# A change to a kernel

A Trainium2 kernel in raw Bass. Each change is traced through the code before it is run; then its result is given, and at the end why.

## The inputs

From the reference program:

~~~python
D_MODEL = 1024
BATCH = 1
SEQ = 256
DEPTH = 2
N_MIXERS = 3
GDN_DK = 128
GDN_DV = 128
GDN_HEADS = D_MODEL // GDN_DK
GDN_CONV = 4
GDN_CHUNK = 64
GDN_QK = GDN_HEADS * GDN_DK
GDN_V = GDN_HEADS * GDN_DV
GDN_IN = 2 * GDN_QK + 2 * GDN_V + 2 * GDN_HEADS
MOBA_DH = 128
MOBA_HEADS = D_MODEL // MOBA_DH
MOBA_BLOCK = 256
MOBA_TOPK = 3
MOBA_QBLOCK = 16
ROPE_THETA = 500000.0
ROPE_DIMS = MOBA_DH // 4
RET_DK = 256
RET_DV = 512
RET_HEADS = D_MODEL // RET_DK
RET_CHUNK = 128
XPOS_BASE = 10000.0
D_FF = ((8 * D_MODEL + 3 * 256 - 1) // (3 * 256)) * 256
DEEPNORM_ALPHA = (2 * DEPTH) ** 0.25
DEEPNORM_BETA = (8 * DEPTH) ** -0.25
LN_EPS = 1e-5
NORM_EPS = 1e-6
NEG_INF = -1e30
F32 = jnp.float32
DEPTH_2 = 1
GRID_W = 64
CTX_LEN = 256
FF_HALF = 2816
F_GROUPS = 4
F_GROUP_DIM = 128
F_WIDTH = F_GROUPS * F_GROUP_DIM
M_HEADS = 4
M_HEAD_DIM = 256
M_WIDTH = M_HEADS * M_HEAD_DIM
CONV_K = 3
CHUNK = 128
N_ADA = 9
EPS = 1e-6
COL_F = 0
COL_Q = COL_F + F_WIDTH
def setup_inputs(seed=0):
    out = dict(first_inputs(seed))
    for name, value in second_inputs(seed + 1).items():
        if name != "x":
            out[name + "_2"] = value
    return out
def setup_inputs(seed=0):
    import zlib
    import numpy as np
    out = dict(_drawn_inputs(seed))
    spreads = {}
    factors = {'a_norm_g': 21.558, 'conv_b_2': 40.029, 'head_g_2': 4.151}
    for name, (base, spread) in spreads.items():
        noise = np.random.default_rng([zlib.crc32(name.encode()), seed]).standard_normal(out[name].shape)
        drawn = base * np.exp(spread * noise) if base else spread * noise
        out[name] = jnp.asarray(drawn.astype(out[name].dtype))
    for name, factor in factors.items():
        out[name] = (out[name] * factor).astype(out[name].dtype)
    return out
~~~

## The kernel

This version passes the check below. Parts that the changes do not touch are left out, as marked.

~~~python
from contextlib import ExitStack
import numpy as np
import concourse.bass as bass
from concourse import mybir
F32 = mybir.dt.float32
F32R = mybir.dt.float32r
ALU = mybir.AluOpType
ACT = mybir.ActivationFunctionType
AX = mybir.AxisListType.X
P = 128
T = 256
TT = T // P
D = 1024
KD = D // P
FF = 2816
KF = FF // P
# ... lines 17 to 19 left out
CC = 256
CHUNK = KD * CC
RING = 3
G_HEADS = 8
G_CHUNK = 64
M_HEADS = 4
MD = 256
# ... lines 27 to 49 left out
COL_F, COL_Q, COL_K, COL_V, COL_O, COL_GATES = 0, 512, 1536, 2560, 3584, 4608
# ... lines 51 to 84 left out
    for name, (at, width) in TABLES.items():
# ... lines 86 to 91 left out
class Segment:
    def __init__(self, name, n, kind, src, k=KD, evicted=None):
        self.name, self.n, self.kind, self.src, self.k = name, n, kind, src, k
        self.evicted = evicted
        self.cut, self.bank, self.before = [0] * n, [0] * n, 0
def walk(q, body):
    for j in range(q.n):
        body(j, q.cut[j], q.bank[j])
def wait_from(eng, sem, value):
    if not isinstance(value, int) or value > 0:
        eng.wait_ge(sem, value)
def build(nc, A, out):
# ... lines 104 to 110 left out
    ah = sb("ah", [P, KD, T], F32R)
    al = sb("al", [P, KD, T], F32R)
    x0 = sb("x0", [P, TT, D])
    x1 = sb("x1", [P, TT, D])
    gb = sb("gb", [P, 2, D])
# ... lines 116 to 123 left out
    def at(name, kb, shape, dt=F32):
        size = int(np.prod(shape[1:])) * 4
        assert kb * 1024 + size <= ARENA * 1024, name
        return nc.alloc_sbuf_tensor_at(name, shape, dt, offset=base + int(kb * 1024))
# ... lines 128 to 132 left out
    xn = at("xn", 66, [P, TT, D])
    tadd = at("tadd", 74, [P, 2, 512])
    ps = [ctx.enter_context(nc.psum_tensor(f"ps{n}", [P, 512], F32)) for n in range(8)]
    def bank(n, a):
        return ps[n][:, :].rearrange("p (a b) -> p a b", a=a)
# ... lines 138 to 144 left out
    def S(name, value=None):
        old, ended = TAKES_OVER.get(name, (name, 0))
        if old not in sems:
            sems[old] = ctx.enter_context(nc.semaphore(old))
        return sems[old] if value is None else (sems[old], value + ended)
    def columns(w, off=0):
        v = w.rearrange("(k p) n -> p k n", p=P)
        def src(j, slot):
            dst = raw[:, slot, :].rearrange("p (k n) -> p k n", k=KD)
# ... lines 154 to 156 left out
    def gate_up(w):
        v = w.rearrange("(k p) n -> p k n", p=P)
        def src(j, slot):
            dst = raw[:, slot, :].rearrange("p (k h n) -> p k h n", k=KD, h=2)
            for h in range(2):
                yield dst[:, :, h, :], v[:, :, bass.ds(j * P + h * FF, P)]
        return src
    def rows(w):
        v = w.rearrange("(k p) n -> p k n", p=P)
        def src(j, slot):
            dst = raw[:, slot, :].rearrange("p (k n) -> p k n", k=2)
            for h in range(2):
                yield dst[:, h:h + 1, :], v[:, bass.ds(j * 2 + h, 1), :]
        return src
    def columns4(w):
        v = w.rearrange("(k p) n -> p k n", p=P)
        def src(j, slot):
            dst = raw[:, slot, 0:4 * CC].rearrange("p (k n) -> p k n", k=4)
# ... lines 175 to 177 left out
    def ada_columns(w):
        v = w.rearrange("(k p) n -> p k n", p=P)
        def src(j, slot):
            dst = raw[:, slot, :].rearrange("p (k n) -> p k n", k=2)
# ... lines 182 to 185 left out
    w_in = A["w_in_2"][0]
    segs = {}
    order = [
# ... lines 189 to 191 left out
        Segment("up0", KF, "B", gate_up(A["f_w13"][0]), evicted="hid"),
        Segment("down0", KF // 2, "W2", rows(A["f_w2"][0])),
        Segment("m_qkv", 12, "A", columns(A["b_w_qkv"][0]), evicted="taken_a"),
        Segment("m_out", 4, "A", columns(A["b_w_out"][0]), evicted="taken_d"),
        Segment("up1", KF, "B", gate_up(A["f_w13"][1]), evicted="hid"),
        Segment("down1", KF // 2, "W2", rows(A["f_w2"][1])),
        Segment("up2", KF, "B", gate_up(A["w13_a_2"][0]), evicted="hid"),
        Segment("down2", KF // 2, "W2", rows(A["w2_a_2"][0])),
        Segment("c_k", 4, "B", columns(w_in, COL_K), evicted="taken_a"),
        Segment("c_v", 4, "A", columns(w_in, COL_V), evicted="taken_d"),
        Segment("up3", KF, "B", gate_up(A["w13_a_2"][0]), evicted="hid"),
        Segment("down3", KF // 2, "W2", rows(A["w2_a_2"][0])),
        Segment("l_k", 4, "B", columns(w_in, COL_K), evicted="taken_a"),
        Segment("l_v", 4, "A", columns(w_in, COL_V), evicted="taken_d"),
        Segment("l_q", 4, "B", columns(w_in, COL_Q), evicted="taken_a"),
        Segment("l_f", 2, "B", columns(w_in, COL_F), evicted="taken_a"),
        Segment("l_o", 4, "B", columns(w_in, COL_O), evicted="taken_a"),
        Segment("l_br", 8, "B", columns(w_in, COL_BR), evicted="taken_a"),
        Segment("four", 4, "B", columns4(A["w_four_2"][0]), k=4, evicted="taken_d"),
        Segment("mproj", 4, "B", columns(A["w_mproj_2"][0]), evicted="taken_d"),
# ... lines 212 to 216 left out
        segs[q.name] = q
# ... lines 218 to 221 left out
        q.cut[j] = c
# ... lines 223 to 238 left out
    def used(name, j):
        return S("used", segs[name].cut[j] + 1)
    def load_stream(sp):
        for r, (q, j) in enumerate(LOADS):
# ... lines 243 to 248 left out
            for dst, src in q.src(j, r % RING):
                sp.dma_start(dst, src).then_inc(S(f"landed{r % RING}"), 16)
    def cut_hi(act, c):
# ... lines 252 to 254 left out
        wait_from(act, *S("used", c - RING + 1))
        act.copy(whi[:, c % RING, :], raw[:, r % RING, :]).then_inc(S("hi_ready"), 1)
    def cut_lo(dve, c):
# ... lines 258 to 260 left out
        dve.tensor_tensor(wlo[:, c % RING, :], raw[:, r % RING, :], whi[:, c % RING, :].bitcast(F32),
                          ALU.subtract).then_inc(S("lo_ready"), 1)
    def cut_ahead(eng, c):
        if c + RING < len(CUTS):
            if eng is nc.scalar:
                cut_hi(eng, c + RING)
            else:
                cut_lo(eng, c + RING)
# ... lines 269 to 274 left out
    def products(pe, out_ap, pairs):
        last = None
        n = len(pairs)
# ... lines 278 to 284 stand in the diff
            slot = c % RING
            if q.kind == "W2":
                w = [p[:, slot, :].rearrange("p (k n) -> p k n", k=2) for p in (whi, wlo)]
                for kk in range(2):
                    k = 2 * j + kk
                    for tt in range(TT):
                        cols_ = slice(tt * P, tt * P + P)
                        for h in range(2):
                            n = slice(512 * h, 512 * h + 512)
                            for i, (x, y) in enumerate([(xh, w[0]), (xh, w[1]), (xl, w[0])]):
                                last = pe.matmul(ps[4 + 2 * tt + h][:, :], x[:, k, cols_], y[:, kk, n],
# ... lines 296 to 301 stand in the diff
            wl = wlo[:, slot, 0:q.k * CC].rearrange("p (k n) -> p k n", k=q.k)
            for f in range(2):
                pairs = []
                for k in range(q.k):
                    cols_ = slice(f * P, f * P + P)
                    if q.kind == "B":
                        pairs += [(wh[:, k, cols_], xh[:, k, :]), (wh[:, k, cols_], xl[:, k, :]),
                                  (wl[:, k, cols_], xh[:, k, :])]
                    else:
                        pairs += [(xh[:, k, cols_], wh[:, k, :]), (xh[:, k, cols_], wl[:, k, :]),
# ... lines 312 to 317 stand in the diff
    half_neg = sm(32)
    a_log, dt_bias = sm(8), sm(8)
    gate_bias = sm(16)
    two = lambda v, n: v.rearrange("(r c) -> r c", c=P)[0:n]
    b_in = A["b_in_2"][0]
# ... lines 323 to 348 left out
    def load_params(act):
        act.dma_start(table[:, :], A["table"]).then_inc(S("tables_in"), 16)
        act.dma_start(x0[:, :, :], A["x"][0].rearrange("(t p) d -> p t d", p=P)).then_inc(S("x_in"), 16)
# ... lines 352 to 355 left out
        act.dma_start(a_log, A["a_a_log"].broadcast_to([P, 8])).then_inc(S("params_in"), 16)
        act.dma_start(dt_bias, A["a_dt_bias"].broadcast_to([P, 8])).then_inc(S("params_in"), 16)
# ... lines 358 to 362 left out
    def params_pe(pe):
        pe.wait_ge(*S("tables_in", 16))
        pe.wait_ge(*S("params_in", 16 * N_PARAM_DMA))
        for g in range(4):
            n = GROUP_ROWS[g]
            last = pe.transpose(ps[3][:, g * P:g * P + n], prow[0:n, g, :], ident[0:n, 0:n])
        last.then_inc(S("cols_ps"), 1)
    def params_act(act):
        act.wait_ge(*S("cols_ps", 1))
        for g in range(4):
# ... lines 373 to 379 stand in the diff
                pe.wait_ge(*S("rows_ready", 2 * (n - 1) + tt + 1))
# ... lines 381 to 387 stand in the diff
        tt, kh = b // 2, b % 2
        return buf[:, 4 * kh:4 * kh + 4, tt * P:tt * P + P]
    def turn_act(act, n, last_of=None):
        for b in range(4):
            if n:
                act.wait_ge(*S("shifted", 4 * (n - 1) + b + 1))
                src = tadd[:, b % 2, :].rearrange("p (a b) -> p a b", a=4)
            else:
                act.wait_ge(*S("turned", b + 1))
                src = bank(4 + b, 4)
            if last_of:
                act.wait_ge(*used(last_of, segs[last_of].n - 1))
            act.copy(feat(ah, b), src).then_inc(S("act_hi"), 1)
    def turn_dve(dve, n, scale=None):
        def lo(b):
            dve.wait_ge(*S("act_hi", 4 * n + b + 1))
            src = tadd[:, b % 2, :].rearrange("p (a b) -> p a b", a=4) if n else bank(4 + b, 4)
            dve.tensor_tensor(feat(al, b), src, feat(ah, b).bitcast(F32), ALU.subtract)\
               .then_inc(S("act_lo"), 1)
        for b in range(4):
            if n:
                if b >= 2:
                    lo(b - 2)
                dve.wait_ge(*S("turned", 4 * n + b + 1))
# ... lines 412 to 418 stand in the diff
            lo(2)
            lo(3)
    def turn_pool(pool, n, shift):
        for b in range(4):
            pool.wait_ge(*S("scaled", 4 * (n - 1) + b + 1))
            v = tadd[:, b % 2, :].rearrange("p (a b) -> p a b", a=4)
            pool.tensor_tensor(v, v, shift(4 * (b % 2)).unsqueeze(2).to_broadcast([P, 4, P]),
                               ALU.add).then_inc(S("shifted"), 1)
# ... lines 427 to 429 left out
    def ln_sums_of_banks(dve, n, q):
        dve.wait_ge(*used(q.name, q.n - 1))
        dve.wait_ge(*S("ln_done", 2 * n))
        for tt in range(TT):
            for h in range(2):
# ... lines 435 to 438 left out
                dve.bn_stats(bn[:, tt, h, :], x0[:, tt, c]).then_inc(S("ln_stats"), 1)
# ... lines 440 to 442 left out
    def ln_sums_of_chunks(dve, n, q):
        for j in range(q.n):
            c = q.cut[j]
            cc = slice(CC * j, CC * j + CC)
            dve.wait_ge(*S("used", c + 1))
            wait_from(dve, *S("ln_done", 2 * n))
# ... lines 449 to 451 left out
            for tt in range(TT):
                dve.bn_stats(bn[:, tt, j, :], x0[:, tt, cc]).then_inc(S("lnc_stats"), 1)
# ... lines 454 to 475 left out
    def ln_affine_pool(pool, n, sem, count):
        for tt in range(TT):
# ... lines 478 to 482 left out
            pool.tensor_tensor(x0[:, tt, :], x0[:, tt, :], gb[:, 1, :], ALU.add)\
                .then_inc(S("ln_done"), 1)
    def ln_rows_load(act, n, g, b):
        if n:
            act.wait_ge(*S("ln_done", 2 * n))
        else:
            act.wait_ge(*S("ada_cols", ADA_PARTS))
        act.dma_start(gb[:, 0, :], g.broadcast_to([P, D])).then_inc(S("gb_in"), 16)
        act.dma_start(gb[:, 1, :], b.broadcast_to([P, D])).then_inc(S("gb_in"), 16)
    fh = at("fh", 0, [P, KF, T], F32R)
# ... lines 493 to 529 stand in the diff
            dve.tensor_tensor(f_act[:, j % RING, :], ps[b][:, T:2 * T], f_sig[:, j % RING, :], ALU.mult)\
               .then_inc(S("hid"), 1)
# ... lines 532 to 541 stand in the diff
    conv_y = at("conv_y", 61, [P, RING, 2 * T])
# ... lines 543 to 571 left out
    def over(mask):
        return mask.unsqueeze(1).to_broadcast([P, HG, P])
    def per_head(c):
        return c.unsqueeze(2).to_broadcast([P, HG, P])
    def small_weight_load(act, n, w, off):
        act.dma_start(g_raw[:, :, :], w.rearrange("(k p) n -> p k n", p=P)[:, :, off:off + 16])\
           .then_inc(S("gates_in"), 16)
    def small_weight_cut(dve, n):
        dve.wait_ge(*S("gates_in", 16 * (n + 1)))
        dve.tensor_copy(swh[:, :, :], g_raw[:, :, :]).then_inc(S("gates_cut"), 1)
# ... lines 582 to 589 stand in the diff
            for k in range(KD):
                pairs += [(ah[:, k, c], swh[:, k, :]), (ah[:, k, c], swl[:, k, :]),
                          (al[:, k, c], swh[:, k, :])]
            last = products(pe, ps[out_bank][:, 16 * tt:16 * tt + 16], pairs)
        last.then_inc(S("gates_ps"), 1)
    def gdn_in_pe(pe):
        pe.wait_ge(*S("act_lo", 4))
# ... lines 597 to 599 left out
    def gdn_in_act(act):
# ... lines 601 to 606 left out
        def body(j, c, b):
            act.wait_ge(*S("used", c + 1))
# ... lines 609 to 618 left out
        def body_z(j, c, b):
            act.wait_ge(*S("used", c + 1))
# ... lines 621 to 1057 left out
    def att_in_act(act):
        q = segs["m_qkv"]
        def body(j, c, b):
            act.wait_ge(*S("used", c + 1))
            if j >= 8:
                dst = a_v[:, :, CC * (j - 8):CC * (j - 8) + CC]
            else:
                dst = a_qk[:, :, bass.ds(j * CC, CC)]
# ... lines 1066 to 1128 left out
    def att_act(act):
# ... lines 1130 to 1134 left out
        def out_parts(h):
            act.wait_ge(*S("att_o", h + 1))
            wait_from(act, *S("o_lo", h - 1))
            act.copy(a_o[:, h % 2, :], ps[h % 2][:, 0:T]).then_inc(S("o_copy"), 1)
            act.wait_ge(*S("o_copy", h + 1))
            act.copy(ah[:, h, :], a_o[:, h % 2, :]).then_inc(S("o_hi"), 1)
        for h in range(8):
# ... lines 1142 to 1148 left out
            act.copy(a_pt[:, h % 2, :], ps[6 + h % 2][:, 0:384]).then_inc(S("pt"), 1)
# ... lines 1150 to 1224 left out
    def ada_row_act(act, part):
        act.wait_ge(*S("ada_used", 4 * part + 4))
        wait_from(act, *S("ada_cols", part - 1))
        act.copy(ada_row[:, part % 2, :], ada_bank(part)[:, 0:256]).then_inc(S("ada_row"), 1)
    def ada_sum_dve(dve, part):
        dve.wait_ge(*S("ada_cols", part + 1))
        dst = ada[:, 8 * part:8 * part + 8, :].rearrange("p (i f) w -> p f i w", f=2)
# ... lines 1232 to 1235 left out
    def mods_dve(dve):
        dve.wait_ge(*S("ada", ADA_PARTS))
        for i, (w, scale, _, g) in enumerate(MODS):
            dve.scalar_tensor_tensor(mod_g[:, i, :], ada[:, 8 * scale:8 * scale + 8, w], 1.0,
                                     col("norm_g", 8 * g, 8), ALU.add, ALU.mult).then_inc(S("mods"), 1)
# ... lines 1241 to 1246 stand in the diff
            .then_inc(S("ctx_in"), 16)
    def mod_scale(i):
        return lambda k: mod_g[:, i, k:k + 4]
# ... lines 1250 to 1279 stand in the diff
        act.wait_ge(*used(q.name, q.n - 1))
        for tt in range(TT):
            for h in range(2):
                act.activation(xn[:, tt, 512 * h:512 * h + 512], y(tt, h), ACT.Square,
                               accum_out=res_ss[:, tt, h:h + 1]).then_inc(S("res_sq"), 1)
    def res_pool(pool, n, x, w):
# ... lines 1286 to 1288 left out
        pool.tensor_scalar(res_rn, res_rn, 1.0 / D, EPS, ALU.mult, ALU.add).then_inc(S("res_a"), 1)
        pool.wait_ge(*S("res_a", 2 * n + 2))
        pool.tensor_tensor(res_rn, res_rn, half_neg[:, 0:2], ALU.pow).then_inc(S("res_rn"), 1)
        for tt in range(TT):
            pool.wait_ge(*S("res_scaled", 4 * n + 2 * tt + 2))
            pool.tensor_tensor(x[:, tt, :], x[:, tt, :], xn[:, tt, :], ALU.add).then_inc(S("res"), 1)
    def res_dve(dve, n, y):
        dve.wait_ge(*S("res_rn", n + 1))
        dve.wait_ge(*S("gate_row", 2 * n + 2))
        for tt in range(TT):
            for h in range(2):
                dve.scalar_tensor_tensor(xn[:, tt, 512 * h:512 * h + 512], y(tt, h),
# ... lines 1301 to 1306 stand in the diff
               .then_inc(S("rms_sq"), 1)
    def rms_pool(pool, n):
        for tt in range(TT):
            c = rms_ss[:, tt:tt + 1]
            pool.wait_ge(*S("rms_sq", 2 * n + tt + 1))
            pool.tensor_scalar(c, c, 1.0 / D, EPS, ALU.mult, ALU.add).then_inc(S("rms_mean"), 1)
            pool.wait_ge(*S("rms_mean", 2 * n + tt + 1))
            pool.tensor_tensor(c, c, half_neg[:, 0:1], ALU.pow).then_inc(S("rms_rn"), 1)
    def rms_dve(dve, n, x):
        for tt in range(TT):
            dve.wait_ge(*S("rms_rn", 2 * n + tt + 1))
            dve.tensor_scalar(xn[:, tt, :], x[:, tt, :], rms_ss[:, tt:tt + 1], None, ALU.mult)\
               .then_inc(S("rows_ready"), 1)
    def ffn_banks(tt, h):
        return ps[4 + 2 * tt + h][:, :]
    NH, W1 = M_HEADS, MD + 1
    kt = at("kt", 0, [P, KD, T])
    k_tok = at("k_tok", 8, [P, TT, D])
    v_aug = at("v_aug", 16, [P, TT, NH, W1])
# ... lines 1326 to 1339 stand in the diff
    m_state = sm(6).rearrange("p (d n) -> p d n", d=2)
    m_nlast, m_dec = (sm(4).rearrange("p (d n) -> p d n", d=2) for _ in range(2))
# ... lines 1342 to 1344 left out
    m_decb = m_cols[:, 64:80].rearrange("p (d n h) -> p d n h", d=2, n=2)
    m_den = sm(4)
# ... lines 1347 to 1353 stand in the diff
            slot = j % RING
            act.activation(dst[:, 2 * j:2 * j + 2, :].rearrange("p a t -> p (a t)"),
                           tap_y[:, slot, :], ACT.Silu).then_inc(S("conv3"), 1)
        for j in range(q.n):
            c = q.cut[j]
            slot, b = j % RING, q.bank[j]
            act.wait_ge(*S("used", c + 1))
            wait_from(act, *S("taps3", 6 * (4 * n + j - RING) + 6))
            for f in range(2):
                act.activation(tap_x[:, slot, T * f:T * f + T], ps[b][:, T * f:T * f + T],
                               ACT.Identity, bias=col("b_in", IN_COL[name] + 2 * j + f))\
                   .then_inc(S("tap_in" if f == 0 else "taken_a"), 1)
# ... lines 1366 to 1373 stand in the diff
            slot, i0 = j % RING, 6 * (4 * n + j)
            dve.wait_ge(*evicted(name, j))
            dve.wait_ge(*S("tap_in", 4 * n + j + 1))
            wait_from(dve, *S("conv3", 4 * n + j - RING + 1))
            k = TAP_COL[name] + 2 * j
            x = [tap_x[:, slot, T * f:T * f + T] for f in range(2)]
            y = [tap_y[:, slot, T * f:T * f + T] for f in range(2)]
            for f in range(2):
                dve.tensor_scalar(y[f], x[f], col("conv_w", 16 + k + f), col("conv_b", k + f),
                                  ALU.mult, ALU.add).then_inc(S("taps3"), 1)
            for f in range(2):
                dve.wait_ge(*S("taps3", i0 + f + 1))
                dve.scalar_tensor_tensor(y[f][:, 1:T], x[f][:, 0:T - 1], col("conv_w", k + f),
                                         y[f][:, 1:T], ALU.mult, ALU.add).then_inc(S("taps3"), 1)
            for f in range(2):
                dve.wait_ge(*S("taps3", i0 + f + 3))
# ... lines 1390 to 1395 stand in the diff
        for j in range(q.n):
            c = q.cut[j]
            dve.wait_ge(*S("used", c + 1))
            dve.tensor_tensor(v_aug[:, :, j, 0:MD], bank(q.bank[j], 2),
                              gb[:, 1, CC * j:CC * j + CC].unsqueeze(1).to_broadcast([P, TT, CC]),
                              ALU.add).then_inc(S("taken_d"), 1)
            cut_ahead(dve, c)
# ... lines 1403 to 1409 stand in the diff
        f = m_gate[:, :, :, 1, :]
        dve.tensor_scalar(m_mx, f, -1.0, 0.0, ALU.mult, ALU.max).then_inc(S("m_soft"), 1)
# ... lines 1412 to 1421 left out
    def tile_of(d, p):
# ... lines 1423 to 1429 stand in the diff
                pe.matmul(ps[4 + d][0:4, tt * P:tt * P + P], m_gate[:, tt, d, 0, :], ident,
# ... lines 1431 to 1436 left out
    def m_rows_dve(dve, n):
# ... lines 1438 to 1447 left out
        for p in range(2):
# ... lines 1449 to 1458 left out
            for d in range(2):
# ... lines 1460 to 1463 left out
                dve.tensor_tensor(m_state[0:4, d, p + 1:p + 2], last, m_rows[0:4, d, T + at_:T + at_ + 1],
                                  ALU.subtract).then_inc(S("m_next"), 1)
# ... lines 1466 to 1481 left out
        else:
            dve.tensor_copy(m_cols[:, 64:80], ps[6][:, 64:80]).then_inc(S("m_cols0"), 1)
            src = ps[6][:, 0:64].rearrange("p (d t c h) -> p (d t) c h", d=2, t=2, c=4)
            dst = m_cols[:, 0:64].rearrange("p (d t c h) -> p (d t) c h", d=2, t=2, c=4)
            dve.tensor_copy(dst[:, :, 0:2, :], src[:, :, 0:2, :]).then_inc(S("m_cols"), 1)
    def m_rows_act(act, n):
        act.wait_ge(*S("m_ddiff", n + 1))
        act.activation(m_dec[0:4, :, :], m_dec[0:4, :, :], ACT.Exp).then_inc(S("m_dec"), 1)
        for p in range(2):
            for d in range(2):
                at_ = tile_of(d, p) * P
                c = slice(at_, at_ + P)
                act.activation(m_wk[0:4, d, c], m_rows[0:4, d, c], ACT.Exp,
                               bias=m_nlast[0:4, d, p:p + 1]).then_inc(S("m_wk"), 1)
# ... lines 1496 to 1502 left out
    def m_cols_pe(pe, n):
        pe.wait_ge(*S("m_wk", 4 * n + 4))
# ... lines 1505 to 1517 left out
    def k_tok_pe(pe, n):
        for b in range(4):
            tt, kh = b // 2, b % 2
            pe.wait_ge(*S("conv3", 4 if n == 0 else 8))
            wait_from(pe, *S("k_tok", 4 * n + b - 1 if b > 1 else 0))
# ... lines 1523 to 1528 stand in the diff
    def k_tok_act(act, n):
        for b in range(4):
# ... lines 1531 to 1534 left out
            act.mul(k_tok[:, tt, 512 * kh:512 * kh + 512], ps[(3, 7)[b % 2]][:, :], MD ** -0.5)\
               .then_inc(S("k_tok"), 1)
    UPDATES = [(0, d, p, h) for p in range(2) for d in range(2) for h in range(NH)] + \
              [(1, d, 0, h) for d in range(2) for h in range(NH)]
    def update_pe(pe, u):
# ... lines 1540 to 1542 left out
        pe.wait_ge(*evicted(("c_v", "l_v")[n], 3))
        pe.wait_ge(*S("ones_col", 1))
# ... lines 1545 to 1550 left out
        last.then_inc(S("cell_ps"), 1)
    def update_act(act, u):
# ... lines 1553 to 1555 left out
        act.wait_ge(*S("k_tok", 4 * n + 4))
        wait_from(act, *S("cell_ps", u - 1))
        act.activation(kw[u % 2][:, :], k_tok[:, tt, h * MD:h * MD + MD], ACT.Copy,
                       scale=m_col[:, d, tt, 1, h:h + 1]).then_inc(S("kw"), 1)
    def update_dve(dve, u):
        n, d, p, h = UPDATES[u]
        dve.wait_ge(*S("cell_ps", u + 1))
# ... lines 1563 to 1571 left out
    def pass_pe(pe, s):
# ... lines 1573 to 1578 left out
        if s == 0:
            pe.wait_ge(*S("k_tok", 8))
# ... lines 1581 to 1628 left out
    def pass_dve(dve, s):
# ... lines 1630 to 1633 left out
        if s < 2:
            dve.wait_ge(*S("gate_ps", 4))
# ... lines 1636 to 1641 left out
        for h in range(NH):
# ... lines 1643 to 1646 left out
            dve.tensor_tensor(nq, nq, ps[1][:, 0:W1], ALU.add).then_inc(S("num"), 1)
# ... lines 1648 to 1652 left out
            dve.tensor_tensor(den, den, nq[:, MD:W1], ALU.max).then_inc(S("hden"), 1)
# ... lines 1654 to 1678 left out
    hmh, hml = at("hmh", 0, [P, KD, T], F32R), at("hml", 8, [P, KD, T], F32R)
# ... lines 1680 to 1683 left out
    def lat_in_act(act):
        for name, dst, func, b0 in (("l_f", xft, ACT.Identity, ("b_in", 0)),
# ... lines 1686 to 1688 left out
            for j in range(q.n):
                c = q.cut[j]
                act.wait_ge(*S("used", c + 1))
# ... lines 1692 to 1698 left out
    def head_norm_pool(pool):
# ... lines 1700 to 1705 left out
        pool.tensor_scalar(h_rn, h_rn, 1.0 / MD, EPS, ALU.mult, ALU.add).then_inc(S("hmean"), 1)
# ... lines 1707 to 1720 left out
    def merge_pe(pe):
# ... lines 1722 to 1742 left out
        for b in range(4):
            tt, kh = b // 2, b % 2
            pe.wait_ge(*S("hnorm", 1))
            for k in range(4):
                f = 4 * kh + k
                last = pe.transpose(ps[4 + b][:, k * P:k * P + P],
                                    hsum[:, tt, f // 2, (f % 2) * P:(f % 2) * P + P], ident)
            last.then_inc(S("hm_ps"), 1)
# ... lines 1751 to 1757 stand in the diff
        for half in range(2):
            for tt in range(TT):
                act.wait_ge(*S("zf_ps", 2 * half + tt + 1))
                wait_from(act, *S("yf_ps", half))
                act.copy(zf[:, tt, :, :].rearrange("p a b -> p (a b)"), ps[tt][:, :])\
                   .then_inc(S("zf"), 1)
            act.wait_ge(*S("yf_ps", half + 1))
            act.copy(yfh[:, 2 * half:2 * half + 2, :], bank(2, 2)).then_inc(S("yf"), 1)
        for b in range(4):
            act.wait_ge(*S("hm", b + 1))
            act.copy(feat(hmh, b), hm_tmp(b)).then_inc(S("hm_hi"), 1)
        skip_cuts(act, "four")
        q = segs["mproj"]
        for j in range(q.n):
            c = q.cut[j]
            act.wait_ge(*S("y_sum", j + 1))
# ... lines 1774 to 1779 stand in the diff
            act.wait_ge(*S("used", c + 1))
            act.copy(y_mix[:, :, CC * j:CC * j + CC], bank(q.bank[j], 2)).then_inc(S("taken_a"), 1)
            cut_ahead(act, c)
# ... lines 1783 to 1785 left out
    def merge_dve(dve):
# ... lines 1787 to 1807 left out
        for j in range(q.n):
            c = q.cut[j]
            dve.wait_ge(*S("used", c + 1))
# ... lines 1811 to 1814 left out
        for j in range(q.n):
            c = q.cut[j]
            y = sig_b[:, 8 + 2 * j:10 + 2 * j, :]
            dve.wait_ge(*S("used", c + 1))
            dve.tensor_tensor(y, bank(q.bank[j], 2), y, ALU.mult).then_inc(S("taken_d"), 1)
            dve.wait_ge(*evicted("mproj", j))
# ... lines 1821 to 1823 left out
            dve.tensor_tensor(al[:, 2 * j:2 * j + 2, :], y, ah[:, 2 * j:2 * j + 2, :].bitcast(F32),
                              ALU.subtract).then_inc(S("y_lo"), 1)
# ... lines 1826 to 1839 left out
    def _(pe):
# ... lines 1841 to 1850 left out
        pe.wait_ge(*S("act_lo", 8))
        ffn_pe(pe, 0)
        turn_pe(pe, 2, xn)
        att_in_pe(pe)
        att_pe(pe)
        pe.wait_ge(*S("o_lo", 8))
# ... lines 1857 to 1882 stand in the diff
        m_rows_pe(pe, 1)
# ... lines 1884 to 1888 left out
        pe.wait_ge(*S("num", 16))
# ... lines 1890 to 1899 stand in the diff
        small_weight_load(act, 0, A["a_w_in"][0], 4096)
        start_cuts(act)
        params_act(act)
        turn_act(act, 0)
# ... lines 1904 to 1913 left out
        turn_act(act, 2, "up0")
        att_in_act(act)
        att_act(act)
# ... lines 1917 to 1947 stand in the diff
        conv_act(act, "l_q", qt)
# ... lines 1949 to 1953 left out
        act.dma_start(tokt[:, :, :, :].rearrange("p a b c -> p (a b c)"), A["tok"])\
# ... lines 1955 to 1966 stand in the diff
            act.dma_start(out[tt * P:tt * P + P, :], x0[:, tt, :]).then_inc(S("out_done"), 16)
        act.wait_ge(*S("out_done", 32))
    @block.vector
    def _(dve):
# ... lines 1971 to 1984 left out
        turn_dve(dve, 2, scale_of("ln2_g", 0))
        att_in_dve(dve)
        att_dve(dve)
# ... lines 1988 to 2015 stand in the diff
        conv_dve(dve, "l_q")
# ... lines 2017 to 2029 left out
    def _(pool):
# ... lines 2031 to 2041 left out
        turn_pool(pool, 2, scale_of("ln2_b", 0))
        ln_affine_pool(pool, 1, "rows_ready", 2)
# ... lines 2044 to 2065 stand in the diff
        gate_rows_pool(pool, 2)
        res_pool(pool, 2, x0, 0)
        rms_pool(pool, 4)
        turn_pool(pool, 8, mod_shift(4))
# ... lines 2070 to 2072 left out
def kernel(**inputs):
# ... lines 2074 to 2079 left out
    A = {name: nc.dram_tensor("in_" + name, v.shape, F32, kind="ExternalInput").ap()
# ... lines 2081 to 2085 left out
~~~

## The check

Each version is built for the chip and then run in the instruction-level simulator with its race detector on. The run must end, and the outputs must be finite and agree with the reference within bounds. A version can fail by a data race, a semaphore race, a deadlock, NaN or inf, wrong values, a read of memory that it has not written, or a refusal by the build. The simulator fills memory that was never written with NaN and refuses most reads of bytes that still belong to an earlier tile. The race detector takes semaphore waits and drains, with what follows from them, as order. Queue order serves between TensorE's matmuls and transposes, except in the row-tile case below; on another engine it does not order a compute instruction's write after an earlier compute instruction's read, whatever the distance. It also counts as data races, when nothing orders them, two engines on one PSUM bank and 32-partition quadrant, reads included; two matmuls from different row tiles of one tiling mode into one bank and quadrant; and two Pool instructions in which different Q7 cores both read or both write the same 16 partitions, the cores being counted from each operand's start partition. A wait on an engine's compute instruction covers its earlier compute instructions. Most reads of SBUF or PSUM bytes last written under another tensor's name are refused, padding included.

## Change 1, to the kernel above

~~~diff
--- before.py
+++ after.py
@@ -278,7 +278,7 @@
         for i, (a, b) in enumerate(pairs):
             last = pe.matmul(out_ap, a, b, start=(i == 0), stop=(i == n - 1))
         return last
-    def stream_pe(pe, name, xh, xl):
+    def stream_pe(pe, name, xh, xl, more=lambda j: None):
         q = segs[name]
         def body(j, c, b):
             pe.wait_ge(*S("lo_ready", c + 1))
@@ -296,6 +296,7 @@
                                                  start=(k == 0 and i == 0),
                                                  stop=(k == KF - 1 and i == 2))
                 last.then_inc(S("used"), 1)
+                more(j)
                 return
             bank_free(pe, q, j)
             wh = whi[:, slot, 0:q.k * CC].rearrange("p (k n) -> p k n", k=q.k)
@@ -312,6 +313,7 @@
                                   (xl[:, k, cols_], wh[:, k, :])]
                 last = products(pe, ps[b][:, f * CC:f * CC + CC], pairs)
             last.then_inc(S("used"), 1)
+            more(j)
         walk(q, body)
     ident, ones = tab("ident"), tab("ones")
     eps_col = sm(1)
@@ -373,7 +375,9 @@
             n = GROUP_ROWS[g]
             last = act.copy(cols[:, g, 0:n], ps[3][:, g * P:g * P + n])
             last.then_inc(S("cols_ready"), 1)
+    TURN_BANK = (4, 4, 4, 4, 0, 0, 0, 4, 4)
     def turn_pe(pe, n, src):
+        bank0 = TURN_BANK[n]
         for b in range(4):
             tt, kh = b // 2, b % 2
             if n:
@@ -381,7 +385,7 @@
             else:
                 pe.wait_ge(*S("x_in", 16))
             for k in range(4):
-                last = pe.transpose(ps[4 + b][:, k * P:k * P + P],
+                last = pe.transpose(ps[bank0 + b][:, k * P:k * P + P],
                                     src[:, tt, (4 * kh + k) * P:(4 * kh + k + 1) * P], ident)
             last.then_inc(S("turned"), 1)
     def feat(buf, b):
@@ -412,7 +416,7 @@
                 dve.wait_ge(*S("act_lo", 4 * n + b - 1 if b >= 2 else 4 * n))
                 g = scale(4 * (b % 2)).unsqueeze(2).to_broadcast([P, 4, P])
                 dve.tensor_tensor(tadd[:, b % 2, :].rearrange("p (a b) -> p a b", a=4),
-                                  bank(4 + b, 4), g, ALU.mult).then_inc(S("scaled"), 1)
+                                  bank(TURN_BANK[n] + b, 4), g, ALU.mult).then_inc(S("scaled"), 1)
             else:
                 lo(b)
         if n:
@@ -493,37 +497,45 @@
     fl = at("fl", 22, [P, KF, T], F32R)
     f_sig = at("f_sig", 44, [P, RING, T])
     f_act = at("f_act", 74, [P, RING, T])
-    def ffn_pe(pe, n, gate=None):
-        stream_pe(pe, f"up{n}", ah, al)
-        if gate is not None:
-            gate_rows_pe(pe, gate)
+    UP_AT, DOWN_AT, GATE_AT = 5, 3, (9, 13)
+    def ffn_pe(pe, n, gate=None, down_turn=None):
+        def up_more(j):
+            if gate is not None and j in GATE_AT:
+                gate_rows_pe(pe, gate, GATE_AT.index(j))
+        def down_more(j):
+            if down_turn and j == DOWN_AT:
+                turn_pe(pe, down_turn, xn)
+        stream_pe(pe, f"up{n}", ah, al, up_more)
         pe.wait_ge(*S("hid_lo", KF * (n + 1)))
-        stream_pe(pe, f"down{n}", fh, fl)
-    def ffn_act(act, n, gate=None):
+        stream_pe(pe, f"down{n}", fh, fl, down_more)
+    def ffn_act(act, n, gate=None, up_work=None, down_work=None):
         q = segs[f"up{n}"]
         def hi(j):
             act.wait_ge(*S("hid", j + (KF * n + 1)))
-            act.copy(fh[:, j, :], f_act[:, j % RING, :])\
-               .then_inc(S("hid_hi"), 1)
+            act.copy(fh[:, j, :], f_act[:, j % RING, :]).then_inc(S("hid_hi"), 1)
         def body(j, c, b):
             act.wait_ge(*S("used", c + 1))
             act.activation(f_sig[:, j % RING, :], ps[b][:, 0:T], ACT.Silu).then_inc(S("silu"), 1)
             if j:
                 hi(j - 1)
             cut_ahead(act, c)
+            if gate is not None and j in GATE_AT:
+                gate_rows_act(act, gate, GATE_AT.index(j))
+            if up_work and j == UP_AT:
+                up_work(act)
         walk(q, body)
         hi(KF - 1)
-        if gate is not None:
-            gate_rows_act(act, gate)
-        q = segs[f"down{n}"]
-        walk(q, lambda j, c, b: cut_ahead(act, c))
-    def ffn_dve(dve, n):
+        def down(j, c, b):
+            cut_ahead(act, c)
+            if down_work and j == DOWN_AT:
+                down_work(act)
+        walk(segs[f"down{n}"], down)
+    def ffn_dve(dve, n, up_work=None, down_work=None):
         q = segs[f"up{n}"]
         def lo(j):
             dve.wait_ge(*S("hid_hi", j + (KF * n + 1)))
-            row = fh[:, j, :]
             dve.tensor_tensor(fl[:, j, :], f_act[:, j % RING, :],
-                              row.bitcast(F32), ALU.subtract).then_inc(S("hid_lo"), 1)
+                              fh[:, j, :].bitcast(F32), ALU.subtract).then_inc(S("hid_lo"), 1)
         def body(j, c, b):
             dve.wait_ge(*S("silu", j + (KF * n + 1)))
             wait_from(dve, *S("hid_lo", j + (KF * n - RING + 1)))
@@ -532,10 +544,15 @@
             if j:
                 lo(j - 1)
             cut_ahead(dve, c)
+            if up_work and j == UP_AT:
+                up_work(dve)
         walk(q, body)
         lo(KF - 1)
-        q = segs[f"down{n}"]
-        walk(q, lambda j, c, b: cut_ahead(dve, c))
+        def down(j, c, b):
+            cut_ahead(dve, c)
+            if down_work and j == DOWN_AT:
+                down_work(dve)
+        walk(segs[f"down{n}"], down)
     HG = 4
     qkv = at("qkv", 0, [P, 24, T])
     gz = at("gz", 24, [P, 8, T])
@@ -582,8 +599,12 @@
         dve.wait_ge(*S("gates_cut", 2 * n + 1))
         dve.tensor_tensor(swl[:, :, :], g_raw[:, :, :], swh[:, :, :].bitcast(F32), ALU.subtract)\
            .then_inc(S("gates_cut"), 1)
-    def gates_pe(pe, n, out_bank, free_sem=None, free=0):
+    def gates_pe(pe, n, out_bank):
         pe.wait_ge(*S("gates_cut", min(2 * n + 2, 4)))
+        if n == 1:
+            pe.wait_ge(*S("gate_row", 4))
+        if n == 2:
+            pe.wait_ge(*S("k_tok", 4))
         for tt in range(TT):
             pairs = []
             c = slice(tt * P, tt * P + P)
@@ -1241,6 +1262,9 @@
         for i, (w, gate, g, factor) in enumerate(GATES):
             dve.scalar_tensor_tensor(gate_c[:, i, :], ada[:, 8 * gate:8 * gate + 8, w], factor,
                                      col("norm_g", 8 * g, 8), ALU.mult, ALU.mult).then_inc(S("mods"), 1)
+    def ones_pool(pool):
+        pool.wait_ge(*used("down3", segs["down3"].n - 1))
+        pool.memset(v_aug[:, :, :, MD:W1], 1.0).then_inc(S("ones_col"), 1)
     def ctx_load(pool):
         pool.wait_ge(*S("st", 8))
         pool.dma_start(x1[:, :, :], A["ctx_2"][0].rearrange("(t p) d -> p t d", p=P))\
@@ -1250,30 +1274,32 @@
     def mod_shift(i):
         w, _, shift, _ = MODS[i]
         return lambda k: ada[:, 8 * shift + k:8 * shift + k + 4, w]
+    g_diag = at("g_diag", 53, [P, D])
+    def gate_diag(n, h):
+        buf = g_diag[:, :] if n < 2 else xn[:, 0, :]
+        return buf[:, 512 * h:512 * h + 512]
     def gate_rows_pool(pool, n):
         pool.wait_ge(*S("mods", 9))
-        pool.wait_ge(*S("act_lo", 4 * (n_turns(n) + 1)))
         if n == 2:
             pool.wait_ge(*S("hm_lo", 4))
+        if n == 3:
+            pool.wait_ge(*S("act_lo", 36))
         for h in range(2):
-            pool.tensor_tensor(xn[:, 0, 512 * h:512 * h + 512].rearrange("p (a b) -> p a b", a=4), over(ident),
+            wait_from(pool, *S("gate_ps", 2 * n))
+            pool.tensor_tensor(gate_diag(n, h).rearrange("p (a b) -> p a b", a=4), over(ident),
                                per_head(gate_c[:, n, 4 * h:4 * h + 4]), ALU.mult)\
                 .then_inc(S("gate_diag"), 1)
-    def n_turns(n):
-        return (4, 6, 7, 8)[n]
-    def gate_rows_pe(pe, n):
-        for h in range(2):
-            pe.wait_ge(*S("gate_diag", 2 * n + h + 1))
-            wait_from(pe, *S("gate_row", 2 * n + h))
-            pe.matmul(ps[3][:, :], ones, xn[:, 0, 512 * h:512 * h + 512], start=True, stop=True)\
-                .then_inc(S("gate_ps"), 1)
-    def gate_rows_act(act, n):
-        for h in range(2):
-            act.wait_ge(*S("gate_ps", 2 * n + h + 1))
-            if n == 0:
-                act.wait_ge(*S("ln_done", 8))
-            wait_from(act, *S("res_scaled", 4 * n))
-            act.copy(gb[:, 0, 512 * h:512 * h + 512], ps[3][:, :]).then_inc(S("gate_row"), 1)
+    def gate_rows_pe(pe, n, h):
+        pe.wait_ge(*S("gate_diag", 2 * n + h + 1))
+        wait_from(pe, *S("gate_row", 2 * n + h))
+        pe.matmul(ps[3][:, :], ones, gate_diag(n, h), start=True, stop=True)\
+            .then_inc(S("gate_ps"), 1)
+    def gate_rows_act(act, n, h):
+        act.wait_ge(*S("gate_ps", 2 * n + h + 1))
+        if n == 0:
+            act.wait_ge(*S("ln_done", 8))
+        wait_from(act, *S("res_scaled", 4 * n))
+        act.copy(gb[:, 0, 512 * h:512 * h + 512], ps[3][:, :]).then_inc(S("gate_row"), 1)
     res_ss = sm(4).rearrange("p (t h) -> p t h", t=2)
     res_rn, rms_ss = sm(2), sm(2)
     def res_act(act, n, y, q):
@@ -1301,6 +1327,9 @@
                                          res_rn[:, tt:tt + 1], gb[:, 0, 512 * h:512 * h + 512],
                                          ALU.mult, ALU.mult).then_inc(S("res_scaled"), 1)
     def rms_act(act, n, x, sem, count, step=1):
+        if n == 0:
+            act.wait_ge(*S("ln_done", 6))
+            act.wait_ge(*S("turned", 16))
         for tt in range(TT):
             act.wait_ge(*S(sem, count + step * tt))
             act.activation(xn[:, tt, :], x[:, tt, :], ACT.Square, accum_out=rms_ss[:, tt:tt + 1])\
@@ -1326,14 +1355,14 @@
     qt = at("qt", 25.125, [P, KD, T])
     hsum = at("hsum", 33.125, [P, TT, NH, MD])
     tap_x = at("tap_x", 41.125, [P, RING, 2 * T])
-    tap_y = at("tap_y", 67, [P, RING, 2 * T])
+    tap_y = at("tap_y", 33.125, [P, RING, 2 * T])
     kw = [at(f"kw{i}", (24.0625, 65.375)[i], [P, MD]) for i in range(2)]
     cell = at("cell", 47.125, [P, 2, NH, 2, W1])
     m_rows = at("m_rows", 41.125, [P, 2, 512])
     m_cm = at("m_cm", 45.125, [P, 2, 256])
     m_a = at("m_a", 67, [P, 2, 256])
     m_em = at("m_em", 69, [P, 2, 256])
-    m_wk = at("m_wk", 71, [P, 2, 256])
+    m_wk = at("m_wk", 39.125, [P, 2, 256])
     m_nq = at("m_nq", 63.25, [P, 2, W1])
     m_gate = sm(32).rearrange("p (t d c h) -> p t d c h", t=2, d=2, c=2)
     m_sp, m_mx = (sm(16).rearrange("p (t d h) -> p t d h", t=2, d=2) for _ in range(2))
@@ -1347,7 +1376,7 @@
     CONVS = {"c_k": 0, "l_k": 1, "l_q": 2}
     IN_COL = {"c_k": 12, "l_k": 12, "l_q": 4}
     TAP_COL = {"c_k": 8, "l_k": 8, "l_q": 0}
-    def conv_act(act, name, dst):
+    def conv_act(act, name, dst, more=lambda j: None):
         q, n = segs[name], CONVS[name]
         def silu(j):
             act.wait_ge(*S("taps3", 6 * (4 * n + j) + 6))
@@ -1366,8 +1395,9 @@
             if j:
                 silu(j - 1)
             cut_ahead(act, c)
+            more(j)
         silu(q.n - 1)
-    def conv_dve(dve, name):
+    def conv_dve(dve, name, more=lambda j: None):
         q, n = segs[name], CONVS[name]
         for j in range(q.n):
             c = q.cut[j]
@@ -1390,6 +1420,7 @@
                 dve.scalar_tensor_tensor(y[f][:, 0:T - 1], x[f][:, 1:T], col("conv_w", 32 + k + f),
                                          y[f][:, 0:T - 1], ALU.mult, ALU.add).then_inc(S("taps3"), 1)
             cut_ahead(dve, c)
+            more(j)
     def values_dve(dve, name):
         q = segs[name]
         dve.wait_ge(*S("vrow_in", 16))
@@ -1403,7 +1434,7 @@
     def m_gates_dve(dve, n):
         dve.wait_ge(*S("gates_ps", n + 2))
         flat_g = m_gate.rearrange("p t d c h -> p t (d c h)")
-        dve.tensor_tensor(flat_g, ps[7][:, 0:32].rearrange("p (t c) -> p t c", t=2),
+        dve.tensor_tensor(flat_g, ps[3][:, 0:32].rearrange("p (t c) -> p t c", t=2),
                           gate_bias.unsqueeze(1).to_broadcast([P, 2, 16]), ALU.add)\
            .then_inc(S("m_gate"), 1)
         dve.wait_ge(*S("m_gate", n + 1))
@@ -1423,7 +1454,7 @@
         return p if d == 0 else 1 - p
     def m_rows_pe(pe, n):
         pe.wait_ge(*S("m_soft", 4 * n + 4))
-        pe.wait_ge(*S("act_lo", 4 * (6 + 2 * n)))
+        pe.wait_ge(*S("scaled", 4 * 7))
         for d in range(2):
             u = tab("uf" if d == 0 else "ub")
             for tt in range(TT):
@@ -1523,6 +1554,8 @@
             dst = ps[(3, 7)[b % 2]]
             if b < 2:
                 pe.wait_ge(*S("m_gate", n + 1))
+            if n == 0 and b == 1:
+                pe.wait_ge(*S("scaled", 4 * 7))
             for k in range(4):
                 last = pe.transpose(dst[:, k * P:k * P + P], kt[:, 4 * kh + k, tt * P:tt * P + P], ident)
             last.then_inc(S("k_tok_ps"), 1)
@@ -1751,7 +1784,7 @@
         pe.wait_ge(*S("yf_lo", 2))
         stream_pe(pe, "four", yfh, yfl)
         pe.wait_ge(*S("hm_lo", 4))
-        stream_pe(pe, "mproj", hmh, hml)
+        stream_pe(pe, "mproj", hmh, hml, lambda j: gate_rows_pe(pe, 2, j - 2) if j >= 2 else None)
         pe.wait_ge(*S("y_lo", 4))
         stream_pe(pe, "w_out", ah, al)
     def merge_act(act):
@@ -1774,6 +1807,8 @@
             act.copy(ah[:, 2 * j:2 * j + 2, :], sig_b[:, 8 + 2 * j:10 + 2 * j, :])\
                .then_inc(S("y_hi"), 1)
             cut_ahead(act, c)
+            if j >= 2:
+                gate_rows_act(act, 2, j - 2)
         q = segs["w_out"]
         for j in range(q.n):
             c = q.cut[j]
@@ -1857,26 +1892,24 @@
         stream_pe(pe, "m_out", ah, al)
         turn_pe(pe, 3, xn)
         pe.wait_ge(*S("act_lo", 16))
-        ffn_pe(pe, 1)
-        turn_pe(pe, 4, xn)
+        ffn_pe(pe, 1, down_turn=4)
         pe.wait_ge(*S("act_lo", 20))
-        ffn_pe(pe, 2, 0)
-        turn_pe(pe, 5, xn)
+        ffn_pe(pe, 2, gate=0, down_turn=5)
         pe.wait_ge(*S("act_lo", 24))
-        gates_pe(pe, 1, 7)
+        ffn_pe(pe, 3, gate=1, down_turn=6)
+        pe.wait_ge(*S("act_lo", 28))
+        gates_pe(pe, 1, 3)
         stream_pe(pe, "c_k", ah, al)
         stream_pe(pe, "c_v", ah, al)
+        pe.wait_ge(*S("res_scaled", 8))
+        turn_pe(pe, 7, xn)
         k_tok_pe(pe, 0)
         m_rows_pe(pe, 0)
         m_cols_pe(pe, 0)
         for u in range(16):
             update_pe(pe, u)
-        turn_pe(pe, 6, xn)
-        pe.wait_ge(*S("act_lo", 28))
-        ffn_pe(pe, 3, 1)
-        turn_pe(pe, 7, xn)
         pe.wait_ge(*S("act_lo", 32))
-        gates_pe(pe, 2, 7)
+        gates_pe(pe, 2, 3)
         for name in ("l_k", "l_v", "l_q"):
             stream_pe(pe, name, ah, al)
         k_tok_pe(pe, 1)
@@ -1890,10 +1923,9 @@
         for name in ("l_f", "l_o", "l_br"):
             stream_pe(pe, name, ah, al)
         merge_pe(pe)
-        gate_rows_pe(pe, 2)
         turn_pe(pe, 8, xn)
         pe.wait_ge(*S("act_lo", 36))
-        ffn_pe(pe, 4, 3)
+        ffn_pe(pe, 4, gate=3)
     @block.scalar
     def _(act):
         load_params(act)
@@ -1917,31 +1949,27 @@
         ln_rows_load(act, 2, A["ln1_g"][1:2], A["ln1_b"][1:2])
         skip_cuts(act, "m_out")
         turn_act(act, 3, "m_out")
-        ffn_act(act, 1)
+        ffn_act(act, 1, up_work=lambda e: rms_act(e, 0, x1, "ctx_in", 16, 0),
+                down_work=lambda e: turn_act(e, 4, "up1"))
         ln_rows_load(act, 3, A["ln2_g"][1:2], A["ln2_b"][1:2])
-        act.wait_ge(*S("ln_done", 8))
-        act.dma_start(gb[:, 1, :], A["b_in_2"][:, COL_V:COL_V + D].broadcast_to([P, D]))\
-           .then_inc(S("vrow_in"), 16)
-        small_weight_load(act, 1, w_in, COL_GATES)
-        rms_act(act, 0, x1, "ctx_in", 16, 0)
-        turn_act(act, 4, "up1")
-        ffn_act(act, 2, 0)
+        def second_rows(e):
+            rms_act(e, 1, x0, "ln_done", 7)
+            e.dma_start(gb[:, 1, :], A["b_in_2"][:, COL_V:COL_V + D].broadcast_to([P, D]))\
+             .then_inc(S("vrow_in"), 16)
+            small_weight_load(e, 1, w_in, COL_GATES)
+        ffn_act(act, 2, gate=0, up_work=second_rows, down_work=lambda e: turn_act(e, 5, "up2"))
         res_act(act, 0, ffn_banks, segs["down2"])
-        rms_act(act, 1, x1, "res", 1)
-        turn_act(act, 5, "up2")
+        ffn_act(act, 3, gate=1, up_work=lambda e: rms_act(e, 2, x1, "res", 1),
+                down_work=lambda e: turn_act(e, 6, "up3"))
+        res_act(act, 1, ffn_banks, segs["down3"])
         m_gates_act(act, 0)
-        conv_act(act, "c_k", kt)
+        conv_act(act, "c_k", kt, lambda j: rms_act(act, 3, x0, "res", 3) if j == 2 else None)
         skip_cuts(act, "c_v")
+        turn_act(act, 7, "c_v")
         k_tok_act(act, 0)
         m_rows_act(act, 0)
         for u in range(16):
             update_act(act, u)
-        rms_act(act, 2, x0, "cell_ps", 16, 0)
-        turn_act(act, 6, "c_v")
-        ffn_act(act, 3, 1)
-        res_act(act, 1, ffn_banks, segs["down3"])
-        rms_act(act, 3, x0, "res", 3)
-        turn_act(act, 7, "up3")
         m_gates_act(act, 1)
         conv_act(act, "l_k", kt)
         skip_cuts(act, "l_v")
@@ -1955,12 +1983,11 @@
            .then_inc(S("tok_in"), 16)
         lat_in_act(act)
         merge_act(act)
-        gate_rows_act(act, 2)
         act.wait_ge(*evicted("w_out", 3))
         res_act(act, 2, mix_rows, segs["w_out"])
         rms_act(act, 4, x0, "res", 5)
         turn_act(act, 8, "w_out")
-        ffn_act(act, 4, 3)
+        ffn_act(act, 4, gate=3)
         res_act(act, 3, ffn_banks, segs["down4"])
         for tt in range(TT):
             act.wait_ge(*S("res", 7 + tt))
@@ -1988,28 +2015,23 @@
         ln_sums_of_chunks(dve, 2, segs["m_out"])
         ln_rows(dve, 2)
         turn_dve(dve, 3, scale_of("ln1_g", 8))
-        ffn_dve(dve, 1)
+        ffn_dve(dve, 1, up_work=lambda e: rms_dve(e, 0, x1), down_work=lambda e: turn_dve(e, 4, mod_scale(0)))
         ln_sums_of_banks(dve, 3, segs["down1"])
         ln_rows(dve, 3, "ln_last")
-        small_weight_cut(dve, 1)
-        rms_dve(dve, 0, x1)
-        turn_dve(dve, 4, mod_scale(0))
-        ffn_dve(dve, 2)
+        def second_rows_dve(e):
+            rms_dve(e, 1, x0)
+            small_weight_cut(e, 1)
+        ffn_dve(dve, 2, up_work=second_rows_dve, down_work=lambda e: turn_dve(e, 5, mod_scale(2)))
         res_dve(dve, 0, ffn_banks)
-        rms_dve(dve, 1, x1)
-        turn_dve(dve, 5, mod_scale(1))
+        ffn_dve(dve, 3, up_work=lambda e: rms_dve(e, 2, x1), down_work=lambda e: turn_dve(e, 6, mod_scale(1)))
         m_gates_dve(dve, 0)
-        conv_dve(dve, "c_k")
+        res_dve(dve, 1, ffn_banks)
+        conv_dve(dve, "c_k", lambda j: rms_dve(dve, 3, x0) if j == 2 else None)
         values_dve(dve, "c_v")
+        turn_dve(dve, 7, mod_scale(3))
         m_rows_dve(dve, 0)
         for u in range(16):
             update_dve(dve, u)
-        rms_dve(dve, 2, x0)
-        turn_dve(dve, 6, mod_scale(2))
-        ffn_dve(dve, 3)
-        res_dve(dve, 1, ffn_banks)
-        rms_dve(dve, 3, x0)
-        turn_dve(dve, 7, mod_scale(3))
         m_gates_dve(dve, 1)
         conv_dve(dve, "l_k")
         values_dve(dve, "l_v")
@@ -2044,22 +2066,21 @@
         ln_pool(pool, 2)
         turn_pool(pool, 3, scale_of("ln1_b", 8))
         ln_affine_pool(pool, 2, "rows_ready", 4)
+        rms_pool(pool, 0)
+        turn_pool(pool, 4, mod_shift(0))
         ln_pool(pool, 3)
         ln_affine_pool(pool, 3, "ln_last", 0)
-        rms_pool(pool, 0)
-        turn_pool(pool, 4, mod_shift(0))
         gate_rows_pool(pool, 0)
+        rms_pool(pool, 1)
+        turn_pool(pool, 5, mod_shift(2))
         res_pool(pool, 0, x1, 0)
-        rms_pool(pool, 1)
-        turn_pool(pool, 5, mod_shift(1))
-        pool.memset(v_aug[:, :, :, MD:W1], 1.0).then_inc(S("ones_col"), 1)
+        gate_rows_pool(pool, 1)
         rms_pool(pool, 2)
-        turn_pool(pool, 6, mod_shift(2))
-        gate_rows_pool(pool, 1)
+        turn_pool(pool, 6, mod_shift(1))
         res_pool(pool, 1, x0, 0)
         rms_pool(pool, 3)
+        ones_pool(pool)
         turn_pool(pool, 7, mod_shift(3))
-        pool.memset(v_aug[:, :, :, MD:W1], 1.0).then_inc(S("ones_col"), 1)
         for s in range(4):
             pass_pool(pool, s)
         head_norm_pool(pool)
~~~

### Trace

1. The diff, in order.
 - `stream_pe` gains a `more(j)` hook after each `used`.
 - `TURN_BANK` sends turns 4, 5 and 6 to PSUM banks 0-3 instead of 4-7; `turn_pe` and `turn_dve` follow it.
 - `ffn_pe/act/dve` take hooks: up chunk 5 for rms work, up chunks 9 and 13 for gate rows, down chunk 3 for the next turn.
 - `gates_pe` loses unused arguments and gains waits on `gate_row` 4 and `k_tok` 4.
 - `ones_pool` is new and waits for `down3`; the two memsets go.
 - `g_diag` is new at 53 KiB; gate rows are split by `h`; the `act_lo` wait by `n_turns` goes.
 - `rms_act` gains two waits for n = 0.
 - `tap_y` moves to 33.125 and `m_wk` to 39.125.
 - The conv helpers get `more`.
 - Mixer gates move from ps[7] to ps[3]; `m_rows_pe` and `k_tok_pe` wait on `scaled` 28.
 - `merge_pe` and `merge_act` do gate 2 inside `mproj`.
 - The PE, Act, DVE and Pool programs run `ffn 3` before `c_k` and `c_v`, with turns 5 and 6 exchanged.

2. Banks of turns 4 to 6. `ps[bank0 + b]` with bank0 = 0 writes banks 0-3 at down chunk 3, while the down products use ps[4..7]. Could an up result still be being read? PE waits `hid_lo` KF*(n+1) before the down stream, and each `hid_lo` follows the Silu and the DVE read of that chunk. Bank 3 holds the gate row: Act copies it at up chunk 13, before `hi(KF - 1)`, whose `hid_hi` precedes the last `hid_lo`. The wait covers the copy. This closes.

3. tadd and f_act. tadd is 74 to 78 KiB and f_act 74 to 77. Turn 4 writes tadd during down1. DVE first waits `turned`, which PE issues after `hid_lo` 44, so every f_act read, DVE's own included, is behind a semaphore. The next f_act write follows `silu`, hence `used` of up2, hence `act_lo` 20. Closed both ways.

4. xn. `rms_act` 0 at up1 chunk 5 overwrites xn. Turn 3's transposes are covered by `turned` 16 and the affine reads of layer norm 2 by `ln_done` 6. Layer norm 3 writes xn only after `ln_sums_of_banks` waits for the last `used` of down1, which PE issues after turn 4. `rms_act` 1 waits `ln_done` 7 and 8, and the same two waits stand before the new position of the DMA into gb[:, 1, :]. rows_ready goes 7, 8 for rms 0 and 9, 10 for rms 1, matching `2 * (n - 1) + tt + 1` for turns 4 and 5.

5. g_diag. It is 4 KiB at 53 to 57, clear of fh (0 to 22), fl (22 to 44) and f_sig (44 to 47). `gate_rows_pool` 0 writes both halves, each read once by PE. For n = 1 the wait is `gate_ps` 2, so both reads of n = 0 are done. cell covers 47.125 to 63.19 but is first written by the updates, after both gates in the new program. No conflict is visible.

6. tap_y is 6144 bytes, 33.125 to 39.125; m_wk is 2048 bytes, 39.125 to 41.125. Both sit on hsum exactly (8 KiB at 33.125). hsum is written in the passes, which need the convolved q and the mixer columns. The exact waits are in left-out lines; nothing printed contradicts them.

7. Mixer gates in ps[3]. `k_tok_pe` at b = 0 waits `m_gate` n+1 before writing ps[3]; at b = 1 it waits `scaled` 28, the last of turn 7 (turns 1 to 7 give 28), before ps[7]. Turn 7 writes banks 4-7 after `res_scaled` 8, which follows the reads of down3. Consistent.

8. Mod indices. Turn 5 is now x0 with mod 2 and turn 6 is x1 with mod 1, matching the exchanged consumers (`ffn 3` on x0, `c_k` on x1). Arithmetic intent holds.

9. The program order against the weight stream. The PE program is now `ffn_pe(pe, 2, gate=0, down_turn=5)`, `ffn_pe(pe, 3, gate=1, down_turn=6)`, then `stream_pe(pe, "c_k", ...)` and `c_v`. The list `order` reads `down2`, `c_k`, `c_v`, `up3`, `down3`. Does any hunk move these entries? The first hunk begins at line 278 with the same number on both sides, so nothing before it, `order` included, has changed.

10. What that order fixes. `segs[q.name] = q` and `q.cut[j] = c` number the cuts; the enumeration itself is in left-out lines, but it is unchanged and it served the former program, which took `c_k` and `c_v` between `down2` and `up3`. Let L be the cut of down2's last chunk. Then c_k is L+1 to L+4, c_v L+5 to L+8, and up3 begins at L+9.

11. Running it. `cut_ahead(eng, c)` cuts c + RING = c + 3. Down2's last chunk cuts L+3, the third chunk of c_k, bringing `hi_ready` and `lo_ready` to L+4. After `act_lo` 24, PE enters up3 chunk 0 with c = L+9 and stops at `pe.wait_ge(*S("lo_ready", c + 1))`, that is L+10.

12. Can anything else cut L+4 onward? Act after `res_act` 0 enters `ffn_act(act, 3, ...)`, whose body first waits `used` c + 1 = L+10; PE has issued `used` only up to L+1. DVE after `res_dve` 0 enters `ffn_dve` 3 and waits `silu` 67, which Act cannot issue. The cuts of L+4 to L+9 come from `cut_ahead` of c_k and c_v chunks, which stand later in all three programs. Is there a `skip_cuts` between? None stands between `ffn 2` and `ffn 3` in the Act program, and the printed uses of it (`m_out`, `c_v`, `four`) only follow their own streams. No increment can bring `lo_ready` from L+4 to L+10.

13. Could loading rescue it? `load_stream` follows LOADS and only fills raw; it does not raise `lo_ready`. The three engines wait on one another.

14. Later places. `gates_pe` 2 waits `k_tok` 4 and gate 2 in `mproj` waits `hm_lo` 4 on Pool; both lie beyond the stop.

15. Forecast. The reuse of banks and buffers holds on the printed lines up to up3. There, on every schedule, PE waits for a cut that only the later `c_k` and `c_v` work can make, Act waits for PE and DVE for Act. A hang should be the first failure; the remaining doubt is the left-out cut numbering.

Verdict before the run: it deadlocks (chance of passing: 5 in 100).

### Result

The version deadlocked.

~~~text
DeadlockException: Deadlock detected!
simulate(): machine quiescent with 18 timeline(s) still parked — deadlock:
  core 0 I-15209: parked on SemWait { wait: SyncWait { sync_type: semaphore, id: 113, ant_name: Some("used"), wait_mode: sem_ge_imm, wait_value: Some(144), wait_reg: None }, receive_overhead_ns: 8 }
  core 0 I-17551: parked on SemWait { wait: SyncWait { sync_type: semaphore, id: 217, ant_name: Some("silu"), wait_mode: sem_ge_imm, wait_value: Some(67), wait_reg: None }, receive_overhead_ns: 11 }
  core 0 I-19067: parked on SemWait { wait: SyncWait { sync_type: semaphore, id: 223, ant_name: Some("low1"), wait_mode: sem_ge_imm, wait_value: Some(9), wait_reg: None }, receive_overhead_ns: 35 }
[cut]
~~~

## Trying a fix

Steps 9 to 12 found it: `used` 144 is their L+10, and `silu` 67 is 22*3 + 1 for up3; `low1` 9 is likely Pool, and the message is cut. The repair must place `up3` and `down3` before `c_k` in `order`, so that cuts, evictions and loads follow the engines.

~~~diff
--- before.py
+++ after.py
@@ -198,8 +198,8 @@
         Segment("up2", KF, "B", gate_up(A["w13_a_2"][0]), evicted="hid"),
         Segment("down2", KF // 2, "W2", rows(A["w2_a_2"][0])),
+        Segment("up3", KF, "B", gate_up(A["w13_a_2"][0]), evicted="hid"),
+        Segment("down3", KF // 2, "W2", rows(A["w2_a_2"][0])),
         Segment("c_k", 4, "B", columns(w_in, COL_K), evicted="taken_a"),
         Segment("c_v", 4, "A", columns(w_in, COL_V), evicted="taken_d"),
-        Segment("up3", KF, "B", gate_up(A["w13_a_2"][0]), evicted="hid"),
-        Segment("down3", KF // 2, "W2", rows(A["w2_a_2"][0])),
         Segment("l_k", 4, "B", columns(w_in, COL_K), evicted="taken_a"),
         Segment("l_v", 4, "A", columns(w_in, COL_V), evicted="taken_d"),
~~~

With up3 directly behind down2, the last `cut_ahead` calls of down2 cut the first three chunks of up3, and down3 does the same for c_k. Names, sizes and counts of the segments stay. The risk lies in left-out lines: the bank numbering and `TAKES_OVER`. A second fault after up3 could appear, so the forecast is a pass with some doubt. Chance of passing: 75 in 100.

The patched version passed the check.

The pass, in the simulator only and not on a chip, confirms that the order of the list was the fault; no second one showed. The patch cures it, changes nothing but the list, adds no wait and gives up no part of the change. The printed lines show no other place to mend. That `low1` 9 belongs to Pool was a guess at left-out lines, and the run does not settle it.

## Why change 1 failed

A chunk can be consumed only after a cut made RING places earlier in list order, so the engine programs must take the segments in the order of `order`. That cuts run RING ahead comes from the printed `cut_ahead`; the loop that numbers them stands in left-out lines, but the patch, which moves only the list, bears out that they are numbered in list order. Before the change, the programs and the list both took `c_k` and `c_v` before `up3`. These are plain semaphore waits, so a chip would hang too; not run there.

The trace in hindsight. Step 12's list of the printed uses of `skip_cuts` omits `l_v`, which stands later too and changes nothing. Steps 9 to 12 decided it, and the patched version, which moves only the list, bears out the cut numbering that step 15 left in doubt. The printed segments up to `down2` hold 115 chunks, so with L = 134 the left-out first ones hold 20, for 135 in all. Steps 4, 5 and 6 rested partly on left-out lines (layer norm 3, the first write of `cell`, the users of `hsum`). The failing run stops before some of that code; the patched version, which keeps those layouts, met no race there in the simulator.

To carry over. When stages of a kernel are moved in the engine programs, check that the list that numbers the streamed weight chunks was moved as well, since each chunk is cut RING places ahead in list order and a consumer that passes over RING or more chunks of that list waits for a cut that only work placed after it in the programs makes.
